# A change to a kernel

A Trainium2 kernel in raw Bass. Each change is traced through the code before it is run; then its result is given, and at the end why.

## The inputs

From the reference program:

~~~python
D_MODEL = 2048
BATCH = 1
SEQ = 256
DEPTH = 2
DIFF_HEADS = 6
DIFF_HD = 64
DIFF_VD = 2 * DIFF_HD
GLA_HEADS = 4
GLA_DK = 64
GLA_DV = 128
GLA_GATE_RANK = 16
GLA_TAU = 16.0
GLA_CHUNK = 64
MLA_HEADS = 6
MLA_Q_RANK = 512
MLA_KV_RANK = 256
MLA_NOPE = 128
MLA_ROPE = 64
MLA_VD = 128
ROPE_THETA = 10000.0
D_FF = 5632
Q_BLOCK = 128
EPS = 1e-6
IN_SPLIT_SIZES = (
    DIFF_HEADS * 2 * DIFF_HD,
    DIFF_HEADS * 2 * DIFF_HD,
    DIFF_HEADS * DIFF_VD,
    GLA_HEADS * GLA_DK,
    GLA_HEADS * GLA_DK,
    GLA_HEADS * GLA_DV,
    GLA_GATE_RANK,
    GLA_HEADS * GLA_DV,
    MLA_Q_RANK,
    MLA_KV_RANK,
    MLA_ROPE,
)
IN_COLS = sum(IN_SPLIT_SIZES)
MIX_WIDTH = DIFF_HEADS * DIFF_VD + GLA_HEADS * GLA_DV + MLA_HEADS * MLA_VD
kernel_name = "hybrid_diffattn_gla_mla_parallel_heads"
_drawn_inputs = setup_inputs
def setup_inputs(seed: int = 0) -> dict:
    key = jax.random.key(seed)
    ks = jax.random.split(key, 24)
    f32 = jnp.float32
    def w(k, shape, fan_in):
        return jax.random.normal(k, shape, f32) * (fan_in ** -0.5)
    def gain(k, shape):
        return 1.0 + 0.02 * jax.random.normal(k, shape, f32)
    return {
        "x": jax.random.normal(ks[0], (BATCH, SEQ, D_MODEL), f32),
        "positions": jnp.broadcast_to(jnp.arange(SEQ, dtype=jnp.int32), (BATCH, SEQ)),
        "attn_norm": gain(ks[1], (DEPTH, D_MODEL)),
        "w_in": w(ks[2], (DEPTH, D_MODEL, IN_COLS), D_MODEL),
        "diff_lambda_q1": 0.1 * jax.random.normal(ks[3], (DEPTH, DIFF_HD), f32),
        "diff_lambda_k1": 0.1 * jax.random.normal(ks[4], (DEPTH, DIFF_HD), f32),
        "diff_lambda_q2": 0.1 * jax.random.normal(ks[5], (DEPTH, DIFF_HD), f32),
        "diff_lambda_k2": 0.1 * jax.random.normal(ks[6], (DEPTH, DIFF_HD), f32),
        "diff_subln": gain(ks[7], (DEPTH, DIFF_VD)),
        "gla_gate_w": w(ks[8], (DEPTH, GLA_GATE_RANK, GLA_HEADS * GLA_DK), GLA_GATE_RANK),
        "gla_gate_b": 0.01 * jax.random.normal(ks[9], (DEPTH, GLA_HEADS * GLA_DK), f32),
        "gla_norm": gain(ks[10], (DEPTH, GLA_DV)),
        "mla_q_norm": gain(ks[11], (DEPTH, MLA_Q_RANK)),
        "mla_w_q_b": w(ks[12], (DEPTH, MLA_Q_RANK, MLA_HEADS * (MLA_NOPE + MLA_ROPE)), MLA_Q_RANK),
        "mla_kv_norm": gain(ks[13], (DEPTH, MLA_KV_RANK)),
        "mla_w_kv_b": w(ks[14], (DEPTH, MLA_KV_RANK, MLA_HEADS * (MLA_NOPE + MLA_VD)), MLA_KV_RANK),
        "w_out": w(ks[15], (DEPTH, MIX_WIDTH, D_MODEL), MIX_WIDTH),
        "ffn_norm": gain(ks[16], (DEPTH, D_MODEL)),
        "w_gate": w(ks[17], (DEPTH, D_MODEL, D_FF), D_MODEL),
        "w_up": w(ks[18], (DEPTH, D_MODEL, D_FF), D_MODEL),
        "w_down": w(ks[19], (DEPTH, D_FF, D_MODEL), D_FF),
        "final_norm": gain(ks[20], (D_MODEL,)),
    }
def setup_inputs(seed=0):
    import zlib
    import numpy as np
    out = dict(_drawn_inputs(seed))
    spreads = {}
    factors = {'diff_subln': 4.107,
     'gla_gate_b': 8.0,
     'gla_norm': 6.468,
     'mla_q_norm': 8.0,
     'mla_kv_norm': 8.0,
     'ffn_norm': 2.921,
     'final_norm': 2.873}
    for name, (base, spread) in spreads.items():
        noise = np.random.default_rng([zlib.crc32(name.encode()), seed]).standard_normal(out[name].shape)
        drawn = base * np.exp(spread * noise) if base else spread * noise
        out[name] = __import__('jax').numpy.asarray(drawn.astype(out[name].dtype))
    for name, factor in factors.items():
        out[name] = (out[name] * factor).astype(out[name].dtype)
    return out
~~~

## The kernel

This version passes the check below. Parts that the changes do not touch are left out, as marked.

~~~python
from contextlib import ExitStack
import numpy as np
import concourse.bass as bass
from concourse import mybir
F32 = mybir.dt.float32
F32R = mybir.dt.float32r
U8 = mybir.dt.uint8
I32 = mybir.dt.int32
ALU = mybir.AluOpType
ACT = mybir.ActivationFunctionType
AX = mybir.AxisListType
P = 128
D_MODEL, SEQ, DEPTH = 2048, 256, 2
DIFF_HEADS, DIFF_HD, DIFF_VD = 6, 64, 128
GLA_HEADS, GLA_DK, GLA_DV, GLA_RANK, GLA_TAU = 4, 64, 128, 16, 16.0
MLA_HEADS, MLA_Q_RANK, MLA_KV_RANK, MLA_NOPE, MLA_ROPE, MLA_VD = 6, 512, 256, 128, 64, 128
ROPE_THETA, D_FF, EPS = 10000.0, 5632, 1e-6
NT = SEQ // P
KT = D_MODEL // P
FT = D_FF // P
NCH = 512
FF_CHUNKS = D_FF // NCH
LEAD = 3
C_DV = 2 * DIFF_HEADS * 2 * DIFF_HD
C_GQ = C_DV + DIFF_HEADS * DIFF_VD
C_GK = C_GQ + GLA_HEADS * GLA_DK
C_GV = C_GK + GLA_HEADS * GLA_DK
C_GR = C_GV + GLA_HEADS * GLA_DV
# ... lines 29 to 40 left out
MLA_PAIRS = MLA_HEADS // 2
U_LATE = U_MLA + 2 * MLA_PAIRS
# ... lines 43 to 50 stand in the diff
X_ADDS = ADDS * (1 + FF_CHUNKS)
QUADS = UNITS // 4
# ... lines 53 to 57 left out
LEVELS = [64, 32, 16, 8, 4, 2, 1, 0]
# ... lines 59 to 67 left out
SCORE_BANK = [4, 5, 5, 6, 6, 6]
# ... lines 69 to 76 left out
    at = {}
# ... lines 78 to 107 left out
    for n, kt in MIX_AT:
# ... lines 109 to 135 left out
def bank_rounds():
    used = {b: 0 for b in (4, 5, 6, 7)}
    of = {}
    def take(layer, key, banks):
        of[layer, key] = {}
        for b in banks:
            of[layer, key][b] = used[b]
            used[b] += 1
    for layer in range(DEPTH):
        for r in range(KT // 2):
            take(layer, ("norm1", r), [norm_bank(layer, "norm1", r)])
        for n in sorted(HOOKS):
            for step in HOOKS[n]:
                if step[0] in BANKS_OF:
# ... lines 150 to 158 stand in the diff
ARENA = 22528
A_PD = 0
# ... lines 161 to 178 left out
assert A_END <= ARENA
K_ID, K_INV, K_LAM, K_END = 0, P, P + MLA_ROPE // 2, P + MLA_ROPE // 2 + 2 * DEPTH
# ... lines 181 to 191 stand in the diff
            final_norm, consts, levels, causal, out):
    with ExitStack() as ctx:
        def sem(name):
            return ctx.enter_context(nc.semaphore(name))
        def sb(name, shape, dt):
            return ctx.enter_context(nc.sbuf_tensor(name, shape, dt))
# ... lines 198 to 204 left out
        def arena(name, shape, dt, word):
            return place(name, shape, dt, arena_at + 4 * word)
# ... lines 207 to 233 left out
        lam_prod = arena("lam_prod", [P, 2 * DIFF_HD], F32, A_CROSS)
        ones = arena("ones", [P, SEQ], F32, A_CROSS)
        e = [arena(f"e{i}", [P, 3 * P], F32, at) for i, at in enumerate((A_E1, A_E2, A_ATT, A_ATT + 3 * P))]
        pt = [arena(f"pt{i}", [P, 3 * P], F32, at) for i, at in enumerate((A_PT, A_KL, A_KL + 3 * P))]
# ... lines 238 to 246 stand in the diff
        row_sb = place("row_sb", [P, W_END], F32, g_at)
        gw_sb = place("gw_sb", [GLA_RANK, GLA_HEADS * GLA_DK], F32, g_at + 4 * W_END)
# ... lines 249 to 256 left out
        act_sb = place("act_sb", [P, NT, NCH], F32, g_at)
        resid = sb("resid", [P, NT, D_MODEL], F32)
        stage = [place(f"stage{i}", [P, 4 * NCH], F32, stage_at + 16 * NCH * i) for i in range(4)]
        w_lo = [place(f"w_lo{i}", [P, 4 * NCH], F32R, stage_at + 16 * NCH * i) for i in range(4)]
        w_hi = [sb(f"w_hi{i}", [P, 4 * NCH], F32R) for i in range(4)]
# ... lines 262 to 272 left out
        rstd_x = sb("rstd_x", [P, NT], F32)
# ... lines 274 to 279 left out
        bank = [ctx.enter_context(nc.psum_tensor(f"bank{i}", [P, NCH], F32)) for i in range(8)]
        full = [sem(f"full{s}") for s in range(4)]
# ... lines 282 to 284 left out
        full_x, hi_made_x, lo_made_x = sem("full_x"), sem("hi_made_x"), sem("lo_made_x")
        hi_made = [sem(f"hi_made{s}") for s in range(4)]
        lo_made = [sem(f"lo_made{s}") for s in range(4)]
        used = [sem(f"used{s}") for s in range(4)]
        acc_out_act = [sem(f"acc_out_act{p}") for p in range(2)]
        acc_out_vec = [sem(f"acc_out_vec{p}") for p in range(2)]
        bank_full = {b: sem(f"bank_full{b}") for b in (4, 5, 6, 7)}
        bank_free = {b: sem(f"bank_free{b}") for b in (4, 5, 6, 7)}
# ... lines 293 to 295 left out
        squared = sem("squared")
        x_added = sem("x_added")
        down_made = sem("down_made")
        ms_made, rstd_made = sem("ms_made"), sem("rstd_made")
        xn_act, xn_vec, gain_taken = sem("xn_act"), sem("xn_vec"), sem("gain_taken")
        xt_hi_made = sem("xt_hi_made")
        m_squared, qa_scaled = sem("m_squared"), sem("qa_scaled")
        qa_hi_made = sem("qa_hi_made")
        roped, krt_cleared = sem("roped"), sem("krt_cleared")
        gate_neg, gate_ln, gate_silu = sem("gate_neg"), sem("gate_ln"), sem("gate_silu")
        span_made, decay_made, level_made = sem("span_made"), sem("decay_made"), sem("level_made")
        gla_mixed, diff_mixed = sem("gla_mixed"), sem("diff_mixed")
# ... lines 308 to 314 stand in the diff
        def e_of(j):
            return (e[j % 2],) if j < MLA_HEADS else e[2 * (j % 2):2 * (j % 2) + 2]
        def mixed(kt):
# ... lines 318 to 325 left out
            return p2[:, t, col - C_GQ:col - C_GQ + n]
        def projected(t, col, n):
# ... lines 328 to 333 stand in the diff
                c, kts = EARLY_UNITS[n]
                return len(kts), EARLY[c][1]
# ... lines 336 to 342 left out
        def _(sp):
            def load_x(c):
                part = slice(c * NCH, (c + 1) * NCH)
# ... lines 346 to 369 left out
            for layer in range(DEPTH):
                def quad(n):
                    return layer * QUADS + n // 4
# ... lines 373 to 401 left out
                def load_gate_up(n0, turn, f):
                    for i in range(8):
                        w = w_gate if i < 4 else w_up
                        load(quad(n0 + i) + turn, n0 + i,
                             halves_of(w, layer, range(4 * (i % 4), 4 * (i % 4) + 4), f * NCH, NCH))
                def load_down(n0, turn, f, chunks=range(4)):
                    for c in chunks:
# ... lines 409 to 419 stand in the diff
                    continue
                for half in range(2):
                    rows_ = slice((FF_CHUNKS - 1) * NCH + half * 2 * P, (FF_CHUNKS - 1) * NCH + (half + 1) * 2 * P)
# ... lines 423 to 425 left out
            sp.wait_ge(act_made, DEPTH * FF_CHUNKS * NT)
            sp.dma_start(last_gain[:, :], final_norm.to_broadcast([P, D_MODEL])).then_inc(setup_in, 16)
            halves_of_row = slice(0, D_MODEL // 2), slice(D_MODEL // 2, D_MODEL)
            for t in range(NT):
                for half, made in zip(halves_of_row, (xn_vec, xn_act)):
                    sp.wait_ge(made, t + 1)
# ... lines 432 to 434 left out
        def _(pe):
# ... lines 436 to 439 left out
            for layer in range(DEPTH):
                def need(s, per_layer, k):
                    pe.wait_ge(s, layer * per_layer + k)
# ... lines 443 to 453 left out
                def unit(n, kts, parity, operand, first, last, turn=0, norm=None, midway=()):
# ... lines 455 to 461 left out
                    for i, kt in enumerate(kts):
# ... lines 463 to 484 left out
                        for t in range(NT):
                            acc = bank[2 * parity + t][:, 0:cols]
# ... lines 487 to 490 left out
                            mm = pe.matmul(acc, b, wh[:, i, :], start=False, stop=last and i == len(kts) - 1)
                    mm.then_inc(used[s], 1)
                def normed(kt):
                    return xt_hi, xt_lo, kt
# ... lines 495 to 501 stand in the diff
                        need(acc_out_vec[parity], R_OUT, r)
                    else:
                        need(x_added, X_ADDS, ADDS + NT * (2 * (r - 1 - R_OUT) + parity + 1))
                def norm_turn(which, rounds, at=None):
                    at = layer if at is None else at
                    for r in rounds:
                        if at == 0 and which == "norm1":
                            pe.wait_ge(x_in[r // 2], 16)
                        else:
                            pe.wait_ge(x_added, at * X_ADDS + NT * (r // 2 + 1) + (ADDS if which == "norm2" else 0))
# ... lines 512 to 514 left out
                        for i in range(2):
                            for t in range(NT):
                                kt = 2 * r + i
# ... lines 518 to 724 left out
                for pair in range(2):
                    for i in range(8):
                        if i < 2:
                            acc_taken(i, R_OUT + pair)
                        if pair == 0 and i % 2 == 0:
                            for kt0 in {kt - kt % 2 for kt in OUT_KT[i // 2]}:
                                copied(("mix_turn", kt0), mix_bank(kt0))
                        n = U_OUT + 8 * pair + i
# ... lines 733 to 779 stand in the diff
                        s = n % 4
                        hi, lo = w_hi[s], w_lo[s]
                        if last and c == 3:
                            hi, lo = w_hi_x, w_lo_x
                            pe.wait_ge(lo_made_x, 1)
                        else:
# ... lines 786 to 812 stand in the diff
            count = [0]
            def link(ins):
                count[0] += 1
                ins.then_inc(act_chain, 1)
                return count[0]
# ... lines 818 to 821 left out
            def round_unit(quad, n):
                s = n % 4
                kts, cols = unit_shape(n)
                act.wait_ge(full[s], made(quad, n) * 32)
                act.activation(w_hi[s][:, 0:kts * cols], stage[s][:, 0:kts * cols], ACT.Copy).then_inc(hi_made[s], 1)
# ... lines 827 to 831 left out
            for layer in range(DEPTH):
                count[0] = 0
                def need(s, per_layer, k):
                    act.wait_ge(s, layer * per_layer + k)
# ... lines 836 to 987 left out
                for n in range(U_FF):
# ... lines 989 to 995 left out
                    if (1 if layer == 0 else 0) <= n < U_FF - LEAD + 1:
                        round_unit(layer * QUADS + (n + LEAD) // 4, n + LEAD)
# ... lines 998 to 1035 stand in the diff
                        round_unit(layer * QUADS + n // 4, n)
                        if c >= 2:
# ... lines 1038 to 1042 left out
                half = slice(D_MODEL // 2, D_MODEL)
# ... lines 1044 to 1057 left out
                def need(s, per_layer, k):
                    pool.wait_ge(s, layer * per_layer + k)
# ... lines 1060 to 1080 left out
        def _(vec):
            count = [0]
            def rest_of_unit(quad, n):
                s = n % 4
                kts, cols = unit_shape(n)
                vec.wait_ge(hi_made[s], made(quad, n))
                vec.tensor_tensor(w_lo[s][:, 0:kts * cols], stage[s][:, 0:kts * cols],
                                  w_hi[s][:, 0:kts * cols].bitcast(F32), ALU.subtract).then_inc(lo_made[s], 1)
# ... lines 1089 to 1097 left out
            for layer in range(DEPTH):
                count[0] = 0
                def need(s, per_layer, k):
                    vec.wait_ge(s, layer * per_layer + k)
                def link(ins):
                    count[0] += 1
                    ins.then_inc(vec_chain, 1)
                    need(vec_chain, VEC_LINKS, count[0])
# ... lines 1106 to 1377 left out
                def diff_scale(g):
                    need(rstd_made, len(POW), POW[f"diff{g}"] + 1)
                    for t in range(NT):
# ... lines 1381 to 1384 left out
                        ins = vec.tensor_tensor(o, o, w, ALU.mult)
# ... lines 1386 to 1404 left out
                def add_to_resid(c, parity, n):
                    complete(n)
                    for t in range(NT):
                        part = resid[:, t, c * NCH:(c + 1) * NCH]
# ... lines 1409 to 1412 left out
                for n in range(U_FF):
# ... lines 1414 to 1422 left out
                            steps[name](arg)
# ... lines 1424 to 1462 stand in the diff
                        need(down_made, 4, c + 1)
                    else:
                        complete(n)
                    part = resid[:, t, c * NCH:(c + 1) * NCH]
                    vec.tensor_tensor(part, bank[LAST_BANK[layer == DEPTH - 1][t, c][0]][:, :], part, ALU.add)\
                       .then_inc(x_added, 1)
# ... lines 1469 to 1476 left out
                def finish(t):
# ... lines 1478 to 1484 left out
                    vec.tensor_tensor(xn[:, t, halves_of_row[1]], resid[:, t, halves_of_row[1]],
                                      last_gain[:, halves_of_row[1]], ALU.mult).then_inc(gain_taken, 1)
                    vec.wait_ge(rstd_made, DEPTH * len(POW) + t + 1)
                    vec.scalar_tensor_tensor(xn[:, t, halves_of_row[0]], resid[:, t, halves_of_row[0]], rstd_x[:, t:t + 1],
                                             last_gain[:, halves_of_row[0]], ALU.mult, ALU.mult).then_inc(xn_vec, 1)
                def finish_down():
                    for t in range(NT):
                        for c in range(4):
# ... lines 1493 to 1507 stand in the diff
                else:
# ... lines 1509 to 1522 left out
    for layer in range(DEPTH):
        first = 0.8 - 0.6 * np.exp(-0.3 * layer)
# ... lines 1525 to 1551 left out
~~~

## The check

Each version is built for the chip and then run in the instruction-level simulator with its race detector on. The run must end, and the outputs must be finite and agree with the reference within bounds. A version can fail by a data race, a semaphore race, a deadlock, NaN or inf, wrong values, a read of memory that it has not written, or a refusal by the build. The simulator fills memory that was never written with NaN and refuses most reads of bytes that still belong to an earlier tile.

## Change 1, to the kernel above

~~~diff
--- before.py
+++ after.py
@@ -43,8 +43,10 @@
 U_OUT = U_LATE + 4 * len(LATE)
 U_FF = U_OUT + 4 * (D_MODEL // NCH)
 BODY = 8 + D_MODEL // NCH
-U_BODY = U_FF + 8
-U_PEEL = U_BODY + BODY * (FF_CHUNKS - 2)
+U_SECOND = U_FF + 8
+U_BODY = U_SECOND + BODY
+FIRST_SET = 2
+U_PEEL = U_BODY + BODY * (FF_CHUNKS - 1 - FIRST_SET)
 U_LAST = U_PEEL + BODY
 UNITS = U_LAST + D_MODEL // NCH
 ADDS = NT * (D_MODEL // NCH)
@@ -150,9 +152,6 @@
                     take(layer, step, BANKS_OF[step[0]](step[1]))
         for r in range(KT // 2):
             take(layer, ("norm2", r), [norm_bank(layer, "norm2", r)])
-        take(layer, ("ff_turn", 0), [6, 7])
-        for b in (6, 7):
-            used[b] += FF_CHUNKS - 1
     return of
 ROUND = bank_rounds()
 POW = {"norm1": 0, "mla": 1, "gla": 2, "diff0": 3, "diff1": 4, "norm2": 5}
@@ -181,11 +180,13 @@
 G_ATTN, G_FFN, G_QA, G_KVA, G_BIAS, G_END = 0, KT, 2 * KT, 2 * KT + 4, 2 * KT + 6, 2 * KT + 8
 W_SUB, W_GLA, W_LAM, W_END = 0, P, 2 * P, 2 * P + 4 * DIFF_HD
 NEG = -1e30
-ACT_LINKS, VEC_LINKS = 9, 65
+ACT_LINKS, VEC_LINKS = 9, 68
+SET_CHUNKS = FF_CHUNKS - FIRST_SET
+DOWN_BANKS = (4, 6), (5, 7), (4, 6), (5, 7)
+TURN_BANKS = (4, 6), (0, 1)
 LAST_ORDER = [[(t, c) for c in range(4) for t in range(NT)], [(t, c) for t in range(NT) for c in range(4)]]
-LAST_BANK = [{(t, c): (2 * (2, 0, 1, 2)[c] + t, *((-1, 6), (-1, 4), (-1, 8), (0, 2))[c]) for c in range(4) for t in range(NT)},
-             {(0, 0): (4, -1, 6), (0, 1): (5, -1, 6), (0, 2): (0, -1, 6), (0, 3): (1, -1, 6),
-              (1, 0): (2, -1, 8), (1, 1): (3, -1, 8), (1, 2): (0, 0, 3), (1, 3): (1, 0, 4)}]
+LAST_BANK = [{(t, c): (2 * (c % 2) + t, *((-1, 6), (-1, 6), (0, 2), (0, 4))[c]) for c in range(4) for t in range(NT)},
+             {(t, c): ((0, 1, 2, 3), (4, 6, 5, 7))[t][c:c + 1] + (-1, 8 if t and c > 1 else 6) for c in range(4) for t in range(NT)}]
 TWO_PI = [int(2 * np.pi * 2 ** n) / 2 ** n - int(2 * np.pi * 2 ** (n - 7)) / 2 ** (n - 7) for n in (4, 11, 18, 25, 32)]
 ROUNDER = 12582912.0
 def program(nc, x, positions, w_in, w_q_b, w_kv_b, w_out, w_gate, w_up, w_down, gate_w, gains, rows,
@@ -238,9 +239,17 @@
         xn = arena("xn", [P, NT, D_MODEL], F32, 16 * SEQ)
         f_hi = [arena(f"f_hi{i}", [P, 4, SEQ], F32R, 4 * SEQ * (2 * i)) for i in range(2)]
         f_lo = [arena(f"f_lo{i}", [P, 4, SEQ], F32R, 4 * SEQ * (2 * i + 1)) for i in range(2)]
-        stage_x = arena("stage_x", [P, 4 * NCH], F32, 32 * SEQ)
-        w_lo_x = arena("w_lo_x", [P, 4 * NCH], F32R, 32 * SEQ)
-        w_hi_x = arena("w_hi_x", [P, 4 * NCH], F32R, 40 * SEQ)
+        xs_hi = arena("xs_hi", [P, 4, 4, P], F32R, 16 * SEQ)
+        xs_lo = arena("xs_lo", [P, 4, 4, P], F32R, 24 * SEQ)
+        xs = arena("xs", [P, 4, 4, P], F32, 24 * SEQ)
+        kept = [arena(f"kept{i}", [P, NCH], F32, 32 * SEQ + NCH * i) for i in range(5)]
+        sums = [arena(f"sums{i}", [P, 3, NCH], F32, 42 * SEQ + 3 * NCH * i) for i in range(2)]
+        sums_lo = [arena(f"sums_lo{i}", [P, 3, NCH], F32R, 42 * SEQ + 3 * NCH * i) for i in range(2)]
+        sums_hi = [arena(f"sums_hi{i}", [P, 3, NCH], F32R, 54 * SEQ + 3 * NCH * i) for i in range(2)]
+        x_whole = arena("x_whole", [P, 8, SEQ], F32, 54 * SEQ)
+        stage_x = arena("stage_x", [P, 4 * NCH], F32, 66 * SEQ)
+        w_lo_x = arena("w_lo_x", [P, 4 * NCH], F32R, 66 * SEQ)
+        w_hi_x = arena("w_hi_x", [P, 4 * NCH], F32R, 74 * SEQ)
         xt_hi = place("xt_hi", [P, KT, SEQ], F32R, xt_at)
         xt_lo = place("xt_lo", [P, KT, SEQ], F32R, xt_at + 4 * KT * SEQ)
         last_gain = place("last_gain", [P, D_MODEL], F32, xt_at)
@@ -308,7 +317,12 @@
         masked, exped, probs_made = sem("masked"), sem("exped"), sem("probs_made")
         sums_inverted = sem("sums_inverted")
         lam_dot, lam_exp = sem("lam_dot"), sem("lam_exp")
-        silu_made, act_made, ft_hi_made = sem("silu_made"), sem("act_made"), sem("ft_hi_made")
+        silu_made, act_made = sem("silu_made"), sem("act_made")
+        turned, ft_hi_made, ft_lo_made = sem("turned"), sem("ft_hi_made"), sem("ft_lo_made")
+        xs_raw, xs_hi_made, xs_made = sem("xs_raw"), sem("xs_hi_made"), sem("xs_made")
+        sum_chain, sums_made, raw_hi_made = sem("sum_chain"), sem("sums_made"), sem("raw_hi_made")
+        first_kept, combined, combine_chain = sem("first_kept"), sem("combined"), sem("combine_chain")
+        gate_made, up_made = sem("gate_made"), sem("up_made")
         positions_made, angles, waves = sem("positions_made"), sem("angles"), sem("waves")
         act_chain, vec_chain = sem("act_chain"), sem("vec_chain")
         stored = sem("stored")
@@ -328,6 +342,10 @@
             return pd[:, t, col:col + n] if col < C_GQ else p2c(t, col, n)
         def made(quad, n):
             return quad + 1 - (n % 4 < 2)
+        def in_set(n):
+            return U_BODY <= n < U_LAST and (n - U_BODY) % BODY < 8 and n % 2 == 0
+        def set_index(n):
+            return (n - U_BODY) // BODY * 4 + (n - U_BODY) % BODY // 2
         def unit_shape(n):
             n %= UNITS
             if n < U_MLA:
@@ -409,11 +427,27 @@
                         load(quad(n0 + c) + turn, n0 + c,
                              [w_down[layer, bass.ds(f * NCH + half * 2 * P, 2 * P), c * NCH:(c + 1) * NCH]
                               for half in range(2)])
+                def load_sets(n0, turn, f):
+                    for i in range(8):
+                        n, m = n0 + i, i // 2
+                        s = n % 4
+                        sp.wait_ge(used[s], quad(n) + turn + 1)
+                        view = stage[s][:, :].rearrange("p (b n) -> p b n", b=4)
+                        for w, at in ((w_gate, 0), (w_up, 2)):
+                            if in_set(n):
+                                src = w[layer, m * P:(m + 8) * P, bass.ds(f * NCH, NCH)]\
+                                    .rearrange("(h k p) n -> p h k n", h=2, k=4)[:, :, 0, :]
+                            else:
+                                src = w[layer, (8 + 2 * m) * P:(10 + 2 * m) * P, bass.ds(f * NCH, NCH)]\
+                                    .rearrange("(k p) n -> p k n", p=P)
+                            sp.dma_start(view[:, at:at + 2, :], src).then_inc(full[s], 16)
                 load_gate_up(U_FF, 0, 0)
-                with sp.Fori(1, FF_CHUNKS - 1) as f:
-                    load_gate_up(U_BODY, 3 * f - 3, f)
-                    load_down(U_BODY + 8, 3 * f - 3, f - 1)
-                load_gate_up(U_PEEL, 0, FF_CHUNKS - 1)
+                load_gate_up(U_SECOND, 0, 1)
+                load_down(U_SECOND + 8, 0, 0)
+                with sp.Fori(FIRST_SET, FF_CHUNKS - 1) as f:
+                    load_sets(U_BODY, 3 * f - 3 * FIRST_SET, f)
+                    load_down(U_BODY + 8, 3 * f - 3 * FIRST_SET, f - 1)
+                load_sets(U_PEEL, 0, FF_CHUNKS - 1)
                 load_down(U_PEEL + 8, 0, FF_CHUNKS - 2)
                 if layer < DEPTH - 1:
                     load_down(U_LAST, 0, FF_CHUNKS - 1, range(4))
@@ -495,7 +529,7 @@
                 def acc_taken(parity, r):
                     if r == 0:
                         if layer:
-                            need(x_added, X_ADDS, NT * (2 + parity))
+                            need(x_added, X_ADDS, NT * (3 + parity))
                         return
                     if r <= R_OUT:
                         need(acc_out_act[parity], R_OUT, r)
@@ -733,47 +767,98 @@
                         unit(n, OUT_KT[i // 2], i % 2, mixed, i < 2, i >= 6)
                         hook(n)
                 norm_turn("norm2", range(KT // 4))
-                def ff_turn(f):
+                def ff_turn(f, banks):
                     pe.wait_ge(act_made, layer * (FF_CHUNKS * NT) + NT * f + NT)
-                    for b in (6, 7):
-                        pe.wait_ge(bank_free[b], ROUND[layer, ("ff_turn", 0)][b] + f + 1)
+                    for half, b in enumerate(banks):
                         for i in range(2):
                             for t in range(NT):
-                                j = 2 * (b - 6) + i
+                                j = 2 * half + i
                                 mm = transpose(bank[b][:, i * SEQ + t * P:i * SEQ + (t + 1) * P],
                                                act_sb[:, t, j * P:(j + 1) * P])
-                        mm.then_inc(bank_full[b], 1)
+                        mm.then_inc(turned, 1)
+                def hidden_in(f):
+                    pe.wait_ge(ft_lo_made, layer * (2 * FF_CHUNKS) + 2 * f + 2)
                 def added(f, n):
                     pe.wait_ge(x_added, layer * X_ADDS + 2 * ADDS + f * ADDS + n)
-                def gate_up(f, n0, turn=0):
+                def gate_up(f, n0):
                     for half in range(2):
                         if n0 == U_FF:
                             acc_taken(half, R_FF)
                         else:
                             pe.wait_ge((silu_made, act_made)[half], layer * (FF_CHUNKS * NT) + NT * f)
-                            added(f - 2, 4 + 4 * half)
                         for u in range(4):
                             unit(n0 + 4 * half + u, range(4 * u, 4 * u + 4), half, normed, u == 0, u == 3,
-                                 turn=turn, norm="norm2" if n0 == U_FF and half == 0 else None)
+                                 norm="norm2" if n0 == U_FF and half == 0 else None)
                             if n0 == U_FF and half == 0 and u == 0:
                                 norm_turn("norm2", range(KT // 4, KT // 2))
                             if half == 0 and u == 1 and n0 != U_FF:
-                                ff_turn(f - 1)
-                def down(f, c, n0, turn=0):
+                                ff_turn(f - 1, TURN_BANKS[0])
+                def blocks(x, n=4):
+                    return x[:, :].rearrange("p (b n) -> p b n", b=n)
+                def product(b, x, w, start, stop):
+                    pe.matmul(bank[b][:, :], x[0], w[0], start=start, stop=False)
+                    pe.matmul(bank[b][:, :], x[0], w[1], start=False, stop=False)
+                    return pe.matmul(bank[b][:, :], x[1], w[0], start=False, stop=stop)
+                def token(t, kt):
+                    return tuple(x[:, kt, t * P:(t + 1) * P] for x in (xt_hi, xt_lo))
+                def set_unit(n, q, f, turn):
+                    s = n % 4
+                    pe.wait_ge(lo_made[s], made(layer * QUADS + n // 4, n) + turn)
+                    raw = [(blocks(w_hi[s])[:, b, :], blocks(w_lo[s])[:, b, :]) for b in range(4)]
+                    summed = [(sums_hi[s // 2][:, b, :], sums_lo[s // 2][:, b, :]) for b in range(3)]
+                    mixed_x = [(xs_hi[:, b, q, :], xs_lo[:, b, q, :]) for b in range(4)]
+                    if q == 0:
+                        pe.wait_ge(act_made, layer * (FF_CHUNKS * NT) + NT * f)
+                        pe.wait_ge(xs_made, layer + 1)
+                    product(0, token(0, q), raw[0], q == 0, False)
+                    product(1, mixed_x[3], raw[2], q == 0, False)
+                    product(2, token(1, q), summed[2], q == 0, False)
+                    if q == 0:
+                        added(f - 2, 8)
+                    product(7, mixed_x[0], summed[1], q == 0, q == 3)
+                    product(5, mixed_x[2], summed[0], q == 0, q == 3)
+                    if q == 0:
+                        hidden_in(f - 1)
+                    product(4, token(0, q + 4), raw[1], q == 0, q == 3)
+                    product(6, mixed_x[1], raw[3], q == 0, q == 3).then_inc(used[s], 1)
+                def pair_unit(n, m, turn):
+                    s = n % 4
+                    pe.wait_ge(lo_made[s], made(layer * QUADS + n // 4, n) + turn)
+                    for i in range(2):
+                        for t in range(NT):
+                            for part in range(2):
+                                b = 2 * part + i
+                                mm = product(2 * t + part, token(t, 8 + 2 * m + i),
+                                             (blocks(w_hi[s])[:, b, :], blocks(w_lo[s])[:, b, :]),
+                                             2 * t + part == 3 and m + i == 0, m == 3 and i == 1)
+                    mm.then_inc(used[s], 1)
+                def gate_up_sets(f, n0, turn=0):
+                    for i in range(8):
+                        if i % 2 == 0:
+                            set_unit(n0 + i, i // 2, f, turn)
+                        else:
+                            pair_unit(n0 + i, i // 2, turn)
+                def down(f, c, n0, turn=0, after_set=True):
                     if c == 0:
-                        for b in (6, 7):
-                            pe.wait_ge(bank_free[b], ROUND[layer, ("ff_turn", 0)][b] + f + 2)
-                        added(f - 1, 6)
-                    elif c == 2:
-                        added(f, 2)
+                        hidden_in(f)
+                        if after_set:
+                            pe.wait_ge(first_kept, layer * SET_CHUNKS + f + 2 - FIRST_SET)
+                            pe.wait_ge(combined, layer * (2 * SET_CHUNKS) + 2 * (f + 1 - FIRST_SET) + 1)
+                    elif c == 1:
+                        if after_set:
+                            pe.wait_ge(combined, layer * (2 * SET_CHUNKS) + 2 * (f + 1 - FIRST_SET) + 2)
                     else:
-                        pe.wait_ge(silu_made if c == 1 else act_made, layer * (FF_CHUNKS * NT) + NT * (f + 2))
-                    def hidden(k):
-                        return f_hi[0], f_lo[0], k
-                    unit(n0 + c, range(4), (2, 0, 2, 1)[c], hidden, True, True, turn=turn)
+                        added(f, 2 * c - 2)
+                    n = n0 + c
+                    s = n % 4
+                    pe.wait_ge(lo_made[s], made(layer * QUADS + n // 4, n) + turn)
+                    for k in range(4):
+                        for t in range(NT):
+                            mm = product(DOWN_BANKS[c][t], tuple(x[0][:, k, t * P:(t + 1) * P] for x in (f_hi, f_lo)),
+                                         (blocks(w_hi[s])[:, k, :], blocks(w_lo[s])[:, k, :]), k == 0, k == 3)
+                    mm.then_inc(used[s], 1)
                 def last_down(f):
-                    for b in (6, 7):
-                        pe.wait_ge(bank_free[b], ROUND[layer, ("ff_turn", 0)][b] + f + 2)
+                    hidden_in(f)
                     last = layer == DEPTH - 1
                     for t, c in LAST_ORDER[last]:
                         n = U_LAST + c
@@ -786,27 +871,30 @@
                             pe.wait_ge(lo_made[s], made(layer * QUADS + n // 4, n))
                         b, was, k = LAST_BANK[last][t, c]
                         added(f + was, k)
-                        acc = bank[b][:, :]
-                        wh = hi[:, :].rearrange("p (k n) -> p k n", n=NCH)
-                        wl = lo[:, :].rearrange("p (k n) -> p k n", n=NCH)
                         for k in range(4):
-                            a, b = (x[1][:, k, t * P:(t + 1) * P] for x in (f_hi, f_lo))
-                            pe.matmul(acc, a, wh[:, k, :], start=k == 0, stop=False)
-                            pe.matmul(acc, a, wl[:, k, :], start=False, stop=False)
-                            mm = pe.matmul(acc, b, wh[:, k, :], start=False, stop=k == 3)
+                            mm = product(b, tuple(x[1][:, k, t * P:(t + 1) * P] for x in (f_hi, f_lo)),
+                                         (blocks(hi)[:, k, :], blocks(lo)[:, k, :]), k == 0, k == 3)
                         mm.then_inc(used[s] if t else down_made, 1)
                         if not last and t == 1 and c >= 2:
+                            added(f - 1, 8)
                             norm_turn("norm1", range(2 * c - 4, 2 * c - 2), layer + 1)
                 gate_up(0, U_FF)
-                with pe.Fori(1, FF_CHUNKS - 1) as f:
-                    gate_up(f, U_BODY, 3 * f - 3)
+                gate_up(1, U_SECOND)
+                for c in range(4):
+                    down(0, c, U_SECOND + 8, after_set=False)
+                added(0, 6)
+                ff_turn(1, TURN_BANKS[0])
+                with pe.Fori(FIRST_SET, FF_CHUNKS - 1) as f:
+                    gate_up_sets(f, U_BODY, 3 * f - 3 * FIRST_SET)
                     for c in range(4):
-                        down(f - 1, c, U_BODY + 8, 3 * f - 3)
-                gate_up(FF_CHUNKS - 1, U_PEEL)
+                        down(f - 1, c, U_BODY + 8, 3 * f - 3 * FIRST_SET)
+                    added(f - 1, 6)
+                    ff_turn(f, TURN_BANKS[0])
+                gate_up_sets(FF_CHUNKS - 1, U_PEEL)
                 for c in range(4):
                     down(FF_CHUNKS - 2, c, U_PEEL + 8)
                     if c == 1:
-                        ff_turn(FF_CHUNKS - 1)
+                        ff_turn(FF_CHUNKS - 1, TURN_BANKS[1])
                 last_down(FF_CHUNKS - 1)
         @block.scalar
         def _(act):
@@ -998,38 +1086,72 @@
                     if n >= U_OUT and (n - U_OUT) % 8 >= 6 and n < U_FF - 1:
                         squares_of(2 * ((n - U_OUT) // 8) + (n - U_OUT) % 2, ADDS)
                 norm2()
-                def ff_turn(f, to):
-                    for b in (6, 7):
-                        act.wait_ge(bank_full[b], ROUND[layer, ("ff_turn", 0)][b] + f + 1)
-                        dst = f_hi[to][:, 2 * (b - 6):2 * (b - 6) + 2, :].rearrange("p a b -> p (a b)")
+                def ff_turn(f, banks, to):
+                    for half, b in enumerate(banks):
+                        act.wait_ge(turned, layer * (2 * FF_CHUNKS) + 2 * f + half + 1)
+                        dst = f_hi[to][:, 2 * half:2 * half + 2, :].rearrange("p a b -> p (a b)")
                         act.activation(dst, bank[b][:, :], ACT.Copy).then_inc(ft_hi_made, 1)
-                def gate_up(f, n0, turn=0):
+                def prepare(n, turn=0, sets=0, between=None):
+                    quad = layer * QUADS + n // 4 + turn
+                    if not in_set(n):
+                        round_unit(quad, n)
+                        return
+                    s = n % 4
+                    act.wait_ge(full[s], made(quad, n) * 32)
+                    act.activation(w_hi[s][:, 0:3 * NCH], stage[s][:, 0:3 * NCH], ACT.Copy).then_inc(raw_hi_made, 1)
+                    if between:
+                        between()
+                    act.wait_ge(sums_made, layer * (4 * SET_CHUNKS) + set_index(n) + 1 + sets)
+                    act.activation(w_hi[s][:, 3 * NCH:], stage[s][:, 3 * NCH:], ACT.Copy)
+                    act.activation(sums_hi[s // 2][:, :, :], sums[s // 2][:, :, :], ACT.Copy).then_inc(hi_made[s], 1)
+                def gate_up(f, n0):
                     for i in range(8):
-                        round_unit(layer * QUADS + (n0 + i + LEAD) // 4 + turn, n0 + i + LEAD)
+                        prepare(n0 + i + LEAD)
                         if i == 1 and n0 != U_FF:
-                            ff_turn(f - 1, 0)
+                            ff_turn(f - 1, TURN_BANKS[0], 0)
                         if i == 3:
                             if n0 == U_FF:
                                 need(rstd_made, len(POW), POW["norm2"] + 1)
-                            act.wait_ge(used[3], layer * QUADS + (n0 + 3) // 4 + 2 + turn)
+                            act.wait_ge(used[3], layer * QUADS + (n0 + 3) // 4 + 2)
                             for t in range(NT):
                                 act.activation(act_sb[:, t, :], bank[t][:, :], ACT.Silu, scale=rstd_x[:, t:t + 1])\
                                    .then_inc(silu_made, 1)
+                        if i == 5 and n0 == U_FF:
+                            act.wait_ge(xs_raw, layer + 1)
+                            act.activation(xs_hi[:, :, :, :], xs[:, :, :, :], ACT.Copy).then_inc(xs_hi_made, 1)
+                def gate_up_sets(f, n0, turn=0, sets=0):
+                    for i in range(8):
+                        if i == 7:
+                            act.wait_ge(used[2], layer * QUADS + (n0 + 6) // 4 + 2 + turn)
+                            act.activation(kept[0][:, :], bank[4][:, :], ACT.Copy).then_inc(first_kept, 1)
+                        prepare(n0 + i + LEAD, turn, sets)
+                def silus(f):
+                    for t in range(NT):
+                        act.wait_ge(gate_made, layer * (SET_CHUNKS * NT) + NT * (f - FIRST_SET) + t + 1)
+                        act.activation(act_sb[:, t, :], kept[2 * t][:, :], ACT.Silu, scale=rstd_x[:, t:t + 1])\
+                           .then_inc(silu_made, 1)
+                def down(f, n0, turn=0, sets=0, after_set=True):
+                    for c in range(4):
+                        if c == 0 and after_set:
+                            silus(f + 1)
+                        prepare(n0 + c + LEAD, turn, sets,
+                                (lambda: ff_turn(f + 1, TURN_BANKS[0], 0)) if c == 3 else None)
                 gate_up(0, U_FF)
-                with act.Fori(1, FF_CHUNKS - 1) as f:
-                    gate_up(f, U_BODY, 3 * f - 3)
-                    for c in range(4):
-                        n = U_BODY + 8 + c + LEAD
-                        round_unit(layer * QUADS + n // 4 + 3 * f - 3, n)
-                gate_up(FF_CHUNKS - 1, U_PEEL)
+                gate_up(1, U_SECOND)
+                down(0, U_SECOND + 8, after_set=False)
+                with act.Fori(FIRST_SET, FF_CHUNKS - 1) as f:
+                    gate_up_sets(f, U_BODY, 3 * f - 3 * FIRST_SET, 4 * f - 4 * FIRST_SET)
+                    down(f - 1, U_BODY + 8, 3 * f - 3 * FIRST_SET, 4 * f - 4 * FIRST_SET)
+                gate_up_sets(FF_CHUNKS - 1, U_PEEL)
                 for c in range(4):
-                    n = U_PEEL + 8 + c + LEAD
+                    if c == 0:
+                        silus(FF_CHUNKS - 1)
                     if c == 1 and layer == DEPTH - 1:
                         act.wait_ge(full_x, 32)
                         act.activation(w_hi_x[:, :], stage_x[:, :], ACT.Copy).then_inc(hi_made_x, 1)
-                    round_unit(layer * QUADS + n // 4, n)
+                    prepare(U_PEEL + 8 + c + LEAD)
                     if c == 1:
-                        ff_turn(FF_CHUNKS - 1, 1)
+                        ff_turn(FF_CHUNKS - 1, TURN_BANKS[1], 1)
                 if layer < DEPTH - 1:
                     for c in range(4):
                         n = U_LAST + c + LEAD
@@ -1424,39 +1546,114 @@
                     if (1 if layer == 0 else 0) <= n < U_FF - LEAD + 1:
                         rest_of_unit(layer * QUADS + (n + LEAD) // 4, n + LEAD)
                 norm2()
-                def ff_turn(f, to):
-                    for b in (6, 7):
-                        vec.wait_ge(bank_full[b], ROUND[layer, ("ff_turn", 0)][b] + f + 1)
-                        vec.wait_ge(ft_hi_made, layer * (2 * FF_CHUNKS) + 2 * f + b - 5)
-                        at = slice(2 * (b - 6), 2 * (b - 6) + 2)
+                def ff_turn(f, banks, to):
+                    for half, b in enumerate(banks):
+                        vec.wait_ge(turned, layer * (2 * FF_CHUNKS) + 2 * f + half + 1)
+                        vec.wait_ge(ft_hi_made, layer * (2 * FF_CHUNKS) + 2 * f + half + 1)
+                        at = slice(2 * half, 2 * half + 2)
                         vec.tensor_tensor(f_lo[to][:, at, :].rearrange("p a b -> p (a b)"), bank[b][:, :],
                                           f_hi[to][:, at, :].rearrange("p a b -> p (a b)").bitcast(F32), ALU.subtract)\
-                           .then_inc(bank_free[b], 1)
-                def gate_up(f, n0, turn=0):
+                           .then_inc(ft_lo_made, 1)
+                def prepare(n, turn=0, sets=0, between=None):
+                    quad = layer * QUADS + n // 4 + turn
+                    if not in_set(n):
+                        rest_of_unit(quad, n)
+                        return
+                    s = n % 4
+                    k = layer * (4 * SET_CHUNKS) + set_index(n) + sets
+                    w, x = stage[s][:, :].rearrange("p (b n) -> p b n", b=4), sums[s // 2]
+                    vec.wait_ge(full[s], made(quad, n) * 32)
+                    vec.tensor_tensor(x[:, 0:2, :], w[:, 1:3, :], w[:, 3:4, :].to_broadcast([P, 2, NCH]), ALU.add)\
+                       .then_inc(sum_chain, 1)
+                    vec.wait_ge(sum_chain, 2 * k + 1)
+                    vec.tensor_tensor(w[:, 3, :], x[:, 0, :], w[:, 2, :], ALU.add).then_inc(sum_chain, 1)
+                    vec.wait_ge(sum_chain, 2 * k + 2)
+                    vec.tensor_tensor(x[:, 2, :], w[:, 3, :], w[:, 0, :], ALU.add).then_inc(sums_made, 1)
+                    if between:
+                        between()
+                    vec.wait_ge(sums_made, k + 1)
+                    vec.wait_ge(raw_hi_made, k + 1)
+                    vec.tensor_tensor(w_lo[s][:, 0:3 * NCH], stage[s][:, 0:3 * NCH], w_hi[s][:, 0:3 * NCH].bitcast(F32),
+                                      ALU.subtract)
+                    vec.wait_ge(hi_made[s], made(quad, n))
+                    vec.tensor_tensor(w_lo[s][:, 3 * NCH:], stage[s][:, 3 * NCH:], w_hi[s][:, 3 * NCH:].bitcast(F32),
+                                      ALU.subtract)
+                    vec.tensor_tensor(sums_lo[s // 2][:, :, :], x[:, :, :], sums_hi[s // 2][:, :, :].bitcast(F32),
+                                      ALU.subtract).then_inc(lo_made[s], 1)
+                def mixed_tokens():
+                    link(vec.tensor_tensor(x_whole[:, :, :], xt_hi[:, 0:8, :].bitcast(F32), xt_lo[:, 0:8, :].bitcast(F32),
+                                           ALU.add))
+                    part = {(t, h): x_whole[:, 4 * h:4 * h + 4, t * P:(t + 1) * P] for t in range(NT) for h in range(2)}
+                    link(vec.tensor_tensor(xs[:, 0, :, :], part[1, 1], part[0, 1], ALU.subtract))
+                    link(vec.tensor_tensor(xs[:, 1, :, :], part[1, 0], xs[:, 0, :, :], ALU.subtract))
+                    vec.tensor_tensor(xs[:, 2, :, :], part[1, 1], part[1, 0], ALU.subtract)
+                    vec.tensor_tensor(xs[:, 3, :, :], part[0, 0], xs[:, 1, :, :], ALU.subtract).then_inc(xs_raw, 1)
+                def gate_up(f, n0):
                     for i in range(8):
-                        rest_of_unit(layer * QUADS + (n0 + i + LEAD) // 4 + turn, n0 + i + LEAD)
+                        prepare(n0 + i + LEAD)
                         if i == 1 and n0 != U_FF:
-                            ff_turn(f - 1, 0)
+                            ff_turn(f - 1, TURN_BANKS[0], 0)
+                        if i == 4 and n0 == U_FF:
+                            mixed_tokens()
+                        if i == 6 and n0 == U_FF:
+                            vec.wait_ge(xs_raw, layer + 1)
+                            vec.wait_ge(xs_hi_made, layer + 1)
+                            vec.tensor_tensor(xs_lo[:, :, :, :], xs[:, :, :, :], xs_hi[:, :, :, :].bitcast(F32), ALU.subtract)\
+                               .then_inc(xs_made, 1)
                         if i == 7:
                             if n0 == U_FF:
                                 need(rstd_made, len(POW), POW["norm2"] + 1)
-                            vec.wait_ge(used[3], layer * QUADS + (n0 + 7) // 4 + 2 + turn)
+                            vec.wait_ge(used[3], layer * QUADS + (n0 + 7) // 4 + 2)
                             for t in range(NT):
                                 vec.wait_ge(silu_made, layer * (FF_CHUNKS * NT) + f * NT + t + 1)
                                 vec.scalar_tensor_tensor(act_sb[:, t, :], bank[2 + t][:, :], rstd_x[:, t:t + 1],
                                                          act_sb[:, t, :], ALU.mult, ALU.mult)\
                                    .then_inc(act_made, 1)
-                def down(c, n0, turn=0):
+                def combine(f, n0, turn):
+                    k = layer * SET_CHUNKS + f - FIRST_SET
+                    vec.wait_ge(used[2], layer * QUADS + (n0 + 6) // 4 + 2 + turn)
+                    vec.wait_ge(first_kept, k + 1)
+                    first, both, gate1, up0, up1 = kept[0], kept[1], kept[2], kept[3], kept[4]
+                    vec.tensor_tensor(both[:, :], bank[6][:, :], first[:, :], ALU.subtract).then_inc(combined, 1)
+                    vec.wait_ge(combined, 2 * k + 1)
+                    vec.tensor_tensor(gate1[:, :], bank[7][:, :], both[:, :], ALU.add).then_inc(combine_chain, 1)
+                    vec.tensor_tensor(up0[:, :], bank[5][:, :], both[:, :], ALU.add)
+                    vec.wait_ge(combine_chain, k + 1)
+                    vec.tensor_tensor(up1[:, :], bank[5][:, :], gate1[:, :], ALU.add).then_inc(combined, 1)
+                def activate(f, n0, turn):
+                    k = layer * SET_CHUNKS + f - FIRST_SET
+                    vec.wait_ge(used[3], layer * QUADS + (n0 + 7) // 4 + 2 + turn)
+                    vec.wait_ge(combined, 2 * k + 2)
+                    vec.tensor_tensor(kept[0][:, :], bank[0][:, :], kept[0][:, :], ALU.add).then_inc(gate_made, 1)
+                    vec.tensor_tensor(kept[2][:, :], bank[2][:, :], kept[2][:, :], ALU.subtract).then_inc(gate_made, 1)
+                    vec.tensor_tensor(kept[3][:, :], bank[1][:, :], kept[3][:, :], ALU.add)
+                    vec.tensor_tensor(kept[4][:, :], bank[3][:, :], kept[4][:, :], ALU.add).then_inc(up_made, 1)
+                    vec.wait_ge(up_made, k + 1)
+                    for t in range(NT):
+                        vec.wait_ge(silu_made, layer * (FF_CHUNKS * NT) + f * NT + t + 1)
+                        vec.scalar_tensor_tensor(act_sb[:, t, :], kept[3 + t][:, :], rstd_x[:, t:t + 1], act_sb[:, t, :],
+                                                 ALU.mult, ALU.mult).then_inc(act_made, 1)
+                def gate_up_sets(f, n0, turn=0, sets=0):
+                    for i in range(8):
+                        if i == 7:
+                            combine(f, n0, turn)
+                        prepare(n0 + i + LEAD, turn, sets)
+                def add_down(c, n0, turn=0):
                     n = n0 + c
                     vec.wait_ge(used[n % 4], layer * QUADS + n // 4 + 2 + turn)
                     for t in range(NT):
                         part = resid[:, t, c * NCH:(c + 1) * NCH]
-                        vec.tensor_tensor(part, bank[2 * (2, 0, 2, 1)[c] + t][:, :], part, ALU.add).then_inc(x_added, 1)
-                    if n == U_PEEL + 9 and layer == DEPTH - 1:
-                        vec.wait_ge(hi_made_x, 1)
-                        vec.tensor_tensor(w_lo_x[:, :], stage_x[:, :], w_hi_x[:, :].bitcast(F32), ALU.subtract)\
-                           .then_inc(lo_made_x, 1)
-                    rest_of_unit(layer * QUADS + (n + LEAD) // 4 + turn, n + LEAD)
+                        vec.tensor_tensor(part, bank[DOWN_BANKS[c][t]][:, :], part, ALU.add).then_inc(x_added, 1)
+                def down(f, n0, turn=0, sets=0, after_set=True):
+                    def between():
+                        add_down(3, n0, turn)
+                        ff_turn(f + 1, TURN_BANKS[0], 0)
+                    for c in range(4):
+                        if c == 0 and after_set:
+                            activate(f + 1, n0 - 8, turn)
+                        if c:
+                            add_down(c - 1, n0, turn)
+                        prepare(n0 + c + LEAD, turn, sets, between if c == 3 else None)
                 def add_last(t, c):
                     n = U_LAST + c
                     if t == 0:
@@ -1493,15 +1690,26 @@
                             add_last(t, c)
                         finish(t)
                 gate_up(0, U_FF)
-                with vec.Fori(1, FF_CHUNKS - 1) as f:
-                    gate_up(f, U_BODY, 3 * f - 3)
-                    for c in range(4):
-                        down(c, U_BODY + 8, 3 * f - 3)
-                gate_up(FF_CHUNKS - 1, U_PEEL)
+                gate_up(1, U_SECOND)
+                down(0, U_SECOND + 8, after_set=False)
+                with vec.Fori(FIRST_SET, FF_CHUNKS - 1) as f:
+                    gate_up_sets(f, U_BODY, 3 * f - 3 * FIRST_SET, 4 * f - 4 * FIRST_SET)
+                    down(f - 1, U_BODY + 8, 3 * f - 3 * FIRST_SET, 4 * f - 4 * FIRST_SET)
+                gate_up_sets(FF_CHUNKS - 1, U_PEEL)
                 for c in range(4):
-                    down(c, U_PEEL + 8)
-                    if c == 1:
-                        ff_turn(FF_CHUNKS - 1, 1)
+                    if c == 0:
+                        activate(FF_CHUNKS - 1, U_PEEL, 0)
+                    else:
+                        add_down(c - 1, U_PEEL + 8)
+                    if c == 1 and layer == DEPTH - 1:
+                        vec.wait_ge(hi_made_x, 1)
+                        vec.tensor_tensor(w_lo_x[:, :], stage_x[:, :], w_hi_x[:, :].bitcast(F32), ALU.subtract)\
+                           .then_inc(lo_made_x, 1)
+                    if c == 2:
+                        ff_turn(FF_CHUNKS - 1, TURN_BANKS[1], 1)
+                    prepare(U_PEEL + 8 + c + LEAD)
+                add_down(3, U_PEEL + 8)
+                vec.wait_ge(x_added, layer * X_ADDS + X_ADDS)
                 assert count[0] == VEC_LINKS, count[0]
                 if layer < DEPTH - 1:
                     last_down()
~~~

### Trace

1. The diff in order.
- Constants: `U_SECOND`, `FIRST_SET = 2`, new `U_BODY`, `U_PEEL`. `bank_rounds` drops `ff_turn`. `VEC_LINKS` goes 65 to 68; `DOWN_BANKS`, `TURN_BANKS` and `LAST_BANK` are set.
- Arena: `xs_hi`, `xs_lo`/`xs`, `kept`, `sums`/`sums_lo`, `sums_hi`/`x_whole`; `stage_x`, `w_lo_x`, `w_hi_x` move. New semaphores and `in_set`, `set_index`.
- SP: `load_sets`. PE: `acc_taken`, `ff_turn`, `set_unit`, `pair_unit`, `down`, `last_down`.
- ACT: `prepare`, `gate_up_sets`, `silus`. DVE: three-stage `prepare`, `mixed_tokens`, `combine`, `activate`, `add_down`.

2. Unit numbers. `U_BODY` = U_FF+20 and `U_PEEL` = U_BODY+12*8 = U_FF+116, the old value 8+12*9. The loop f=2..9 has 8 trips, turns 0,3,..,21. `set_index(U_PEEL)` = 32; on trip f=9, `sets` = 28 and unit U_BODY+12 has index 4, also giving 32. One layer has 36 = 4*SET_CHUNKS. These agree.

3. Arena words with SEQ=256. f buffers 0..4096; `xs_hi` 4096..6144; `xs` 6144..8192; `kept` 8192..10752 (42*256); `sums` to 13824 (54*256); `sums_hi` to 16896 (66*256); `x_whole` 13824..15872; `stage_x` to 18944; `w_hi_x` to 20992, below 22528. Live buffers do not overlap apart from the intended aliases.

4. Is the product algebra right? Let a,b be token block 0 (halves 0,1), c,d block 1. `load_sets` takes tiles m and m+4, so blocks are g0,g1,u0,u1. The sums are g1+u1, u0+u1, block 3 becomes g1+u0+u1, the last is g0+g1+u0+u1. `xs` is d-b, b+c-d, d-c, a-b-c+d. Bank 4 = b·g1.
- up0 = bank1+bank5+bank6-bank4: the u0 coefficient is (a-b-c+d)+(b+c-d)=a; u1 is (d-c)+(b+c-d)=b; g1 is 0.
- gate1 = bank2-(bank7+bank6-bank4): g0 gives c; g1 gives c-(b+c-d)+b=d; u0 and u1 cancel.
- up1 = bank3+bank5+bank7+bank6-bank4: u0 gives (d-b)+(b+c-d)=c; u1 gives (d-c)+(d-b)+(b+c-d)=d; g1 is 0.
- gate0 = bank0+bank4. The pair units cover kt 8..15 in banks 0..3, `2 * t + part`, matching `activate`. Values are right.

5. Accumulation flags. Banks 0,1,2 start at q=0 of the set unit; bank 3 starts in the first pair unit by `2 * t + part == 3 and m + i == 0`. Banks 4..7 run q=0..3. Each bank carries one group, so the Trainium skill's PSUM page rule that a group's first matmul clears its bank's bits is met.

6. Loads and `used`. `load_sets` waits `quad(n) + turn + 1`; completion of unit n is read elsewhere as `n // 4 + 2`, so unit n-4 is complete at `n // 4 + 1`. Two DMAs give 32 per unit, matching `made(...) * 32`. The sums buffer of the same s//2 was last read by a unit at least four earlier, so `full[s]` orders the reuse.

7. Set `prepare`, k=0. DVE writes sums 0,1 (sum_chain 1), waits 1, writes block 3 (2), waits 2, writes sum 2 (sums_made 1). ACT copies blocks 0..2 meanwhile, which DVE does not write. DVE overwrites those blocks with `w_lo` only after `raw_hi_made` 1. ACT reads block 3 and `sums` after `sums_made`; DVE overwrites them after `hi_made[s]`. Count per set is two `sum_chain`, matching 2k.

8. Token mixes. Does `mixed_tokens` read finished xt? At i==4 DVE has passed `hi_made` for U_FF+7, whose load needed `used` of U_FF+3, which consumed kt 12..15; hence all xt. Three `link` calls explain 65+3=68. `xs` is overwritten as `xs_lo` only after `xs_hi_made`. `x_whole` is consumed before `sums_made`, which ACT awaits before writing `sums_hi`.

9. First chunks. `ff_turn(0)` writes banks 4,6 with no `bank_free` wait. `act_made` for chunk 0 comes from DVE after its norm2 reads and after ACT's silu, so earlier readers are behind it. `down(0)` c=0 waits ft_lo_made 2; c=1 uses 5,7, also clear; c=2 waits 2 adds; c=3 waits 4.

10. Chunk f=2, banks. q=0 waits act_made 4, freeing 0..3; `added(0, 8)` frees 5,7; `hidden_in(1)` frees 4,6 after the turn. Then `down(1)`: c=0 waits first_kept 1 and combined 1 (banks 4 and 6 read), c=1 combined 2 (5,7 read). `added(1, 6)` precedes the turn into 4,6, after c=2 has been added. Middle f=5: first_kept 4, combined 7 then 8. Peel f=10: 9, 17, 18, equal to SET_CHUNKS totals. Turned counts 2f+half+1 follow for f=0..10.

11. `kept` reuse. ACT rewrites `kept[0]` after its wait for `used[2]`, which PE signals behind its wait for `act_made` and so behind ACT's silu; DVE rewrites `kept[2]` after silu_made. `both` is awaited by combined 2k+1, `gate1` by combine_chain. `up0` has no increment, but combined 2k+2 sits on a later DVE instruction; the skill's TensorE page calls the DVE queue strict FIFO. Each DVE operation has at most one PSUM input, as the skill's PSUM page requires.

12. Can c=3 deadlock? ACT copies blocks 0..2, then waits `turned`. PE needs down c=3 (added 4) and added 6, made by DVE `add_down(0..2)` before its prepare, and `act_made` from `activate` at c=0. DVE then does `add_down(3)` and waits for ft_hi. The weight for c=3 was prepared at c=0. No cycle. In the peel, ACT turns after preparing U_LAST and DVE before U_LAST+1, the same order.

13. Last down. Layer 0: c=0 uses 0,1 after `hidden_in(10)`, c=1 uses 2,3 after act_made, c=2 waits 2 adds, c=3 waits 4. Norm1 turns wait `added(9, 8)`, covering 4..7 now that rounds no longer count them. Layer 1 r=0 waits 96+6 and 96+8; with the extra eight adds implied by base 2*ADDS these are c=2 and c=3, the last users of banks 0,1 and 2,3. Layer 1: 0..3 free; 4,6 after 6 adds; 5,7 after 8. DVE's closing wait 96 equals adds through chunk 9.

14. Moved buffers. `xn` overlays `xs_hi`/`xs_lo`, and is written after final adds, past all set units. `stage_x` and the wider arena use meet attention buffers; the SP waits near that load and the Pool waits are left out, so nothing there is counted as a fault.

15. Weighing. No printed line leads to a failure. The riskiest new access is DVE overwriting `stage`/`sums` in place, closed by `raw_hi_made` and `hi_made[s]`; the next is PE reuse of banks 4..7, closed by `first_kept`, `combined` and `added`. The forecast is a pass, with remaining doubt on hidden arena users.

Verdict before the run: it passes the check (chance of passing: 77 in 100).

### Result

The version passed the check. It also gave the right result on a Trainium2 chip.

## Why change 1 passed

A near version failed with a data race:

~~~text
RaceCondition: Single-core race (core 0)
READ(resid) without proper synchronization with prior op WRITE(resid) which is DVE instruction #1871, but this READ is only synchronized with DVE instructions through #1870.
Prior Instruction I-12193 : DVE TensorTensor wait:S[used3]>=100 out=[dt.float32@resid_set+1536:[[4096, 128], [1, 512]]] in=[dt.float32@bank5_set:[[512, 128], [1, 512]], dt.float32@resid_set+1536:[[4096, 128], [1, 512]]] op=AluOpType.add  update:S[x_added]++1
[cut]
~~~

From that version to this one:

~~~diff
--- before.py
+++ after.py
@@ -1710,5 +1710,5 @@
                     prepare(U_PEEL + 8 + c + LEAD)
                 add_down(3, U_PEEL + 8)
-                vec.wait_ge(x_added, layer * X_ADDS + FF_CHUNKS * ADDS)
+                vec.wait_ge(x_added, layer * X_ADDS + X_ADDS)
                 assert count[0] == VEC_LINKS, count[0]
                 if layer < DEPTH - 1:
~~~

The tightest place is the last layer's final add. The code gives `ADDS` = 8 and `X_ADDS` = 96. `added` counts from 2*ADDS = 16, so chunk 9 ends at 16 + 80 = 96 in a layer, 192 in layer 1. The new line `vec.wait_ge(x_added, layer * X_ADDS + X_ADDS)` waits for exactly that before the last adds.

The near version waited for `FF_CHUNKS * ADDS` = 88, or 184, which chunk 8 already meets. What remained was an indirect order: in layer 1, `LAST_BANK` gives all t = 0 products (-1, 6), so PE waits for 190, and `down_made` passes that to DVE. Six adds of chunk 9 are covered. The seventh, 191, is t = 0, c = 3.

The message's write fits: `bank5` is `DOWN_BANKS[3][0]`, offset 1536 is c = 3, and `used3` >= 100 points to layer 1 (likely). The read is synchronised only through #1870. The reader is likely `add_last(0, 3)`, whose printed body waits for `down_made` when t = 0 and then reads and rewrites the same slice of `resid`; the reading instruction itself is cut from the message.

The rule, from the message and the VectorE skill page, is that DVE program order does not make a same-engine read after write safe. Layer 0 is covered there by a product that waits for 4 adds of chunk 10. The rest holds by the recounted waits on banks 4 to 7 and the block algebra.

The trace in hindsight. The forecast was right. Steps 4, 5, 7, 10 and 12 carried it, and their algebra and counts recount correctly.

Step 13 gave the deciding number, "DVE's closing wait 96 equals adds through chunk 9", but named no `resid` read that depends on it; step 15 ranked stage reuse and banks 4 to 7 instead. 

Step 11 is weakly founded: it closes the unsignalled `up0` write by "strict FIFO". The later read does wait for `combined` 2k+2, signalled by the following DVE instruction, so this rests on in-order completion; the simulator accepted it.

Step 14 rested on left-out lines, and steps 9 and 13 partly on them. The run settles the arena doubt for the checked inputs.

To carry over. When accumulated adds on one buffer move between chunks in a raw semaphore kernel, count the add semaphore from its true base and check that each later read-modify-write on the same Vector queue waits for the last add to its own slice, not merely for a bank to be free.
